# A change to a kernel

A Trainium2 kernel in raw Bass. Each change is traced through the code before it is run; then its result is given, and at the end why.

## The inputs

From the reference program:

~~~python
D_MODEL = 1024
BATCH = 1
SEQ = 128
DEPTH = 2
DEC_BATCH = 1
DEC_SEQ = 512
PAST_LEN = 128
GRID_W = 64
BLOCK = 128
WINDOW = 128
ATTN_HEADS = 8
KV_HEADS = 2
GROUP = ATTN_HEADS // KV_HEADS
HEAD_DIM = 64
D_ATTN = ATTN_HEADS * HEAD_DIM
D_ATTN_IN = D_ATTN + 2 * KV_HEADS * HEAD_DIM
RWKV_HEADS = 8
RWKV_HEAD_DIM = 64
D_RWKV = RWKV_HEADS * RWKV_HEAD_DIM
LORA_W = 64
LORA_A = 64
LORA_G = 128
D_RWKV_IN = 3 * D_RWKV + 2 * LORA_W + 2 * LORA_A + LORA_G
D_IN_AB = D_ATTN_IN + D_RWKV_IN
SHIFT_WIDTH = 3
ROPE_BASE = 10000.0
D_CONV = D_MODEL
CONV_WIDTH = 31
PEER_HEADS = 8
N_KEYS = 128
N_EXPERTS = N_KEYS * N_KEYS
D_QUERY = 256
PEER_TOPK = 16
N_EVEN = (DEPTH + 1) // 2
N_ODD = DEPTH // 2
RMS_EPS = 1e-6
LN_EPS = 1e-5
GN_EPS = 64e-5
kernel_name = 'hybrid_diffusion_prefix_trunk_step'
~~~

The reference program's inputs, by name, type and shape:

~~~text
x_prompt: float32 [1, 128, 1024]
x_sample: float32 [1, 512, 1024]
cache_k: float32 [1, 1, 128, 2, 64]
cache_v: float32 [1, 1, 128, 2, 64]
state_rwkv: float32 [1, 1, 2, 8, 64, 64]
c: float32 [1, 1024]
c_ctx: float32 [1024]
mod_w: float32 [2, 1024, 6144]
mod_b: float32 [2, 6144]
norm_g: float32 [2, 2, 1024]
ab_w_in: float32 [1, 1024, 2688]
ab_w_out: float32 [1, 1024, 1024]
ab_sink: float32 [1, 8]
ab_shift_w: float32 [1, 3, 1920]
ab_k_k: float32 [1, 512]
ab_k_a: float32 [1, 512]
ab_r_k: float32 [1, 512]
ab_w0: float32 [1, 2, 512]
ab_w2: float32 [1, 2, 64, 512]
ab_a0: float32 [1, 2, 512]
ab_a2: float32 [1, 2, 64, 512]
ab_g2: float32 [1, 128, 512]
ab_gn_g: float32 [1, 512]
ab_gn_b: float32 [1, 512]
cv_w_pw1: float32 [1, 1024, 2048]
cv_b_pw1: float32 [1, 2048]
cv_w_dw: float32 [1, 31, 1024]
cv_b_dw: float32 [1, 1024]
cv_ln_g: float32 [1, 1024]
cv_ln_b: float32 [1, 1024]
cv_w_pw2: float32 [1, 1024, 1024]
cv_b_pw2: float32 [1, 1024]
peer_w_q: float32 [2, 1024, 2048]
peer_keys: float32 [2, 2, 8, 128, 128]
peer_u: float32 [2, 16384, 1024]
peer_v: float32 [2, 16384, 1024]
final_g: float32 [1024]
~~~

## The kernel

This version passes the check below. Parts that the changes do not touch are left out, as marked.

~~~python
from contextlib import ExitStack
import numpy as np
import concourse.bass as bass
from concourse import mybir
F32 = mybir.dt.float32
U32 = mybir.dt.uint32
ALU = mybir.AluOpType
ACT = mybir.ActivationFunctionType
AXX = mybir.AxisListType.X
P = 128
D = 1024
KD = D // P
T_CTX, T_LAT = 128, 512
T = T_CTX + T_LAT
NT = T // P
DEPTH = 2
HEADS, KV, HD = 8, 2, 64
D_ATTN = HEADS * HD
D_AIN = D_ATTN + 2 * KV * HD
D_RW = 512
NCC = D_RW // P
# ... lines 22 to 24 left out
PH, NKEY, TOPK = 8, 128, 16
NEXP = NKEY * NKEY
GRID_W = 64
CH = 64
NEG = -1.0e30
LOW = -3.0e38
SQ = 384
# ... lines 32 to 100 left out
    def step(ins, wait=True):
# ... lines 102 to 107 left out
def phase_modulation(K):
    nc, io = K.nc, K.io
    NCH = 6 * D // 512
    RING = 4
    with ExitStack() as mem:
        sb = lambda n, s, d=F32: mem.enter_context(nc.sbuf_tensor(n, s, d))
# ... lines 114 to 117 left out
        rows = sb("mod_rows", [2, DEPTH, 6, D])
        normg = sb("mod_normg", [2, DEPTH, 2, D])
        ps = mem.enter_context(nc.psum_tensor("mod_ps", [P, 8, 512], F32))
# ... lines 121 to 125 left out
        with nc.Block() as block:
# ... lines 127 to 160 left out
            def _(dve):
# ... lines 162 to 164 left out
                for layer in range(DEPTH):
                    with dve.Fori(0, NCH // RING) as i:
                        for r in range(RING):
                            dve.wait_ge(chunk_done, i * RING + (layer * NCH + r + 1 + RING))
                            cols = bass.ds((i * RING + (layer * NCH + r)) * 512, 512)
# ... lines 170 to 177 left out
def phase_norm(K, layer, site, h, hT):
# ... lines 179 to 181 left out
    with ExitStack() as mem:
        sb = lambda n, s, d=F32: mem.enter_context(nc.sbuf_tensor(tag + n, s, d))
        rows = sb("rows", [P, 2, 2, D])
# ... lines 185 to 188 left out
        ps = mem.enter_context(nc.psum_tensor(tag + "ps", [P, 8, 512], F32))
        rows_in, squares, mean_done, root_done = K.sem(tag + "rows_in"), K.sem(tag + "squares"), K.sem(tag + "mean"), K.sem(tag + "root")
        rstd_done, scaled, h_done, turned, hT_done = (K.sem(tag + n) for n in ("rstd", "scaled", "h_done", "turned", "hT_done"))
        with nc.Block() as block:
# ... lines 193 to 222 left out
            def _(pe):
                for t in range(NT):
                    pe.wait_ge(h_done, t + 1)
                    for b in range(2):
# ... lines 227 to 229 left out
                        for k in range(4):
                            last = nc.tensor.transpose(ps[:, n % 8, k * P:(k + 1) * P], h[:, t, (4 * b + k) * P:(4 * b + k + 1) * P], ident[:])
                        last.then_inc(turned, 1)
def phase_experts(K, layer, h, hT, yacc):
# ... lines 234 to 236 left out
    R = 8
    G = TOPK
    PAIR = [0, 1, 2, 0, 1]
    QCHUNK = {0: 0, 2: 1}
    with ExitStack() as mem:
        sb = lambda n, s, d=F32: mem.enter_context(nc.sbuf_tensor(tag + n, s, d))
# ... lines 243 to 272 left out
        ps = mem.enter_context(nc.psum_tensor(tag + "ps", [P, 4, D], F32))
# ... lines 274 to 281 left out
        carried = K.sem(tag + "carried")
# ... lines 283 to 289 left out
        after = lambda hd, t: (hd + (t + 2) // NT, (t + 2) % NT)
        pair_of = lambda hd, a: 3 if not isinstance(hd, int) or hd > 1 else 3 - a
        with nc.Block() as block:
# ... lines 293 to 300 left out
            def _(pool):
# ... lines 302 to 326 left out
                def rows(hd):
# ... lines 328 to 345 left out
            def _(dve):
                def choosing(hd, t):
# ... lines 348 to 361 left out
                    V = nc.vector
# ... lines 363 to 431 left out
                def weigh(hd, t):
                    n = at(hd, t)
                    dve.wait_ge(gelu_ready, n + 1)
                    nc.vector.tensor_tensor(wgt[:, t, :], gelu[:, t, :], gate[:, bass.ds(n * G, G)], ALU.mult).then_inc(wgt_ready, 1)
# ... lines 436 to 451 left out
                dve.sem_inc(u_used, R)
# ... lines 453 to 470 left out
            def _(act):
# ... lines 472 to 484 left out
                def copy_queries(hd, a):
                    act.wait_ge(q_done, hd * 2 + (a + 3))
                    nc.scalar.copy(qT[:], ps[:, pair_of(hd, a), SQ:1024]).then_inc(q_copied, 1)
# ... lines 488 to 496 left out
                for b in range(4):
                    act.wait_ge(keys_turned, b + 1)
                    nc.scalar.copy(keysT[:, 4 * b:4 * b + 4, :].rearrange("p c n -> p (c n)"), ps[:, b, 0:512]).then_inc(keysT_done, 1)
# ... lines 500 to 511 left out
            def _(pe):
                def queries(hd, a):
# ... lines 514 to 519 left out
                    for k in range(KD):
                        nc.tensor.matmul(ps[:, b, SQ:512], wring[:, a, k, :], hT[:, k, 0:T_CTX], start=(k == 0), stop=(k == KD - 1))
                        last = nc.tensor.matmul(ps[:, b, 512:1024], wring[:, a, k, :], hT[:, k, T_CTX:T], start=(k == 0), stop=(k == KD - 1))
                    last.then_inc(q_done, 1)
                def score(hd, a):
                    pe.wait_ge(q_copied, hd * 2 + (a + 1))
                    for t in range(NT):
                        last = nc.tensor.matmul(ps[:, pair_of(hd, a), SQ + t * P:SQ + (t + 1) * P], qT[:, t * P:(t + 1) * P],
                                                keysT[:, bass.ds(hd * 2 + a, 1), :].rearrange("p a n -> p (a n)"), start=True, stop=True)
                    last.then_inc(s_done, 1)
# ... lines 530 to 542 left out
                pe.sem_inc(q_done, 2)
                pe.sem_inc(v_used, R)
                pe.wait_ge(keys_in, 16)
                for b in range(4):
                    for j in range(4):
                        c = 4 * b + j
                        last = nc.tensor.transpose(ps[:, b, j * P:(j + 1) * P], keys[:, (c % 2) * PH + c // 2, :], ident[:])
                    last.then_inc(keys_turned, 1)
# ... lines 551 to 560 left out
def phase_gate_add(K, layer, site, y, tag):
    nc = K.nc
    with ExitStack() as mem:
        rows = mem.enter_context(nc.sbuf_tensor(tag + "rows", [P, 2, D], F32))
        rows_in, gated, added = K.sem(tag + "rows_in"), K.sem(tag + "gated"), K.sem(tag + "added")
        with nc.Block() as block:
# ... lines 567 to 571 left out
            def _(dve):
                dve.wait_ge(rows_in, 32)
                nc.vector.tensor_tensor(y[:, 0, :], y[:, 0, :], rows[:, 0, :], ALU.mult).then_inc(gated, 1)
                nc.vector.tensor_tensor(y[:, 1:NT, :], y[:, 1:NT, :], rows[:, 1, :].unsqueeze(1).to_broadcast([P, NT - 1, D]), ALU.mult).then_inc(gated, 1)
# ... lines 576 to 581 left out
        sb = lambda n, s: mem.enter_context(nc.sbuf_tensor(f"peer{layer}_{n}", s, F32))
# ... lines 583 to 596 left out
def phase_vectors(K):
    nc, io = K.nc, K.io
    with ExitStack() as mem:
        rows = mem.enter_context(nc.sbuf_tensor("vec_rows", [P, 3, P], F32))
        ps = mem.enter_context(nc.psum_tensor("vec_ps", [P, 3, P], F32))
        rows_in, cleared, turned, copied = K.sem("vec_rows_in"), K.sem("vec_cleared"), K.sem("vec_turned"), K.sem("vec_copied")
        with nc.Block() as block:
            @block.sync
            def _(sp):
# ... lines 606 to 612 left out
                for j in range(2):
                    sp.dma_start(rows[0:TAP_ROWS, 1 + j, :], taps[j]).then_inc(rows_in, 16)
            @block.vector
            def _(dve):
                nc.vector.memset(rows[:], 0.0).then_inc(cleared, 1)
# ... lines 618 to 622 left out
            def _(pe):
                pe.wait_ge(rows_in, 16 * (len(VEC_ROWS) + 2))
                for j in range(3):
                    last = nc.tensor.transpose(ps[:, j, :], rows[:, j, :], K.ident[:])
                last.then_inc(turned, 1)
def phase_inproj(K, hT, qT, kT, vT, u):
# ... lines 629 to 633 left out
    with ExitStack() as mem:
        wring = mem.enter_context(nc.sbuf_tensor("in_wring", [P, RING, KD, P], F32))
        pad = mem.enter_context(nc.sbuf_tensor("in_pad", [P, RING, PAD], F32))
        ps = mem.enter_context(nc.psum_tensor("in_ps", [P, RING, 1024], F32))
# ... lines 638 to 641 left out
        with nc.Block() as block:
            @block.sync
            def _(sp):
# ... lines 645 to 652 left out
                with sp.Fori(0, (NB - NA) // RING) as i:
                    for r in range(RING):
                        sp.wait_ge(block_done, i * RING + (NA + r + 1))
                        sp.dma_start(wring[:, r], w[:, :, bass.ds(i * RING * P + (NA + r) * P, P)]).then_inc(w_in[r], 16)
            @block.tensor
            def _(pe):
                def project(r):
                    for k in range(KD):
                        nc.tensor.matmul(ps[:, r, SQ:512], wring[:, r, k, :], hT[:, k, 0:T_CTX], start=(k == 0), stop=(k == KD - 1))
                        last = nc.tensor.matmul(ps[:, r, 512:1024], wring[:, r, k, :], hT[:, k, T_CTX:T], start=(k == 0), stop=(k == KD - 1))
                    last.then_inc(block_done, 1)
                pe.sem_inc(block_done, RING)
# ... lines 665 to 674 left out
            def _(act):
                act.sem_inc(copied, RING)
# ... lines 677 to 680 left out
                with act.Fori(0, (NB - NA) // RING) as i:
                    for r in range(RING):
# ... lines 683 to 685 left out
                        nc.scalar.copy(pad[:, r, T_CTX + 3:T + 3], ps[:, r, 512:1024]).then_inc(copied, 1)
            @block.vector
            def _(dve):
                nc.vector.memset(pad[:], 0.0).then_inc(padded, RING)
                with dve.Fori(0, (NB - NA) // RING) as i:
                    for r in range(RING):
                        dve.wait_ge(copied, i * RING + (RING + NA + r + 1))
                        for tap in range(3):
                            for n, (c, width, start) in enumerate(segs):
                                dst = u[:, bass.ds(i * RING + r, 1), c:c + width].rearrange("p a t -> p (a t)")
                                src = pad[:, r, start + tap:start + tap + width]
# ... lines 697 to 704 left out
                        dve.sem_inc(padded, 1)
def phase_attention(K, qT, kT, vT, mixT):
    nc, io, ident = K.nc, K.io, K.ident
    with ExitStack() as mem:
        sb = lambda n, s, d=F32: mem.enter_context(nc.sbuf_tensor("at_" + n, s, d))
        rope, perm, mask = sb("rope", [P, 2, T_LAT]), sb("perm", [P, P]), sb("mask", [P, 7 * P])
# ... lines 711 to 716 left out
        ps_t = mem.enter_context(nc.psum_tensor("at_ps_t", [P, 2, 512], F32))
        ps_o = mem.enter_context(nc.psum_tensor("at_ps_o", [P, 2, 512], F32))
# ... lines 719 to 722 left out
        blocks = [(4, [0]), (4, [None, 1, 2]), (0, [None, 1, 2, 3]), (0, [None, 2, 3, 4]), (0, [None, 3, 4])]
        items = [(t, c, g) for t in range(NT) for c in range(4) for g in range(2)]
        with nc.Block() as block:
            @block.sync
            def _(sp):
# ... lines 728 to 731 left out
                sp.dma_start(mask[:], K.const["amask"]).then_inc(const_in, 16)
# ... lines 733 to 738 left out
            def _(pe):
                for n in range(NT + 1):
                    src = vT[:, n * P:(n + 1) * P] if n < NT else kT[:, 0:P]
                    last = nc.tensor.transpose(ps_t[:, n // 4, (n % 4) * P:(n % 4 + 1) * P], src, ident[:])
                    if n == 3:
                        last.then_inc(kv_turned, 1)
                pe.wait_ge(const_in, 96)
                nc.tensor.transpose(ps_t[:, 1, 2 * P:3 * P], kctx[:], ident[:]).then_inc(kv_turned, 1)
                for n in range(5):
                    if n >= 2:
                        pe.wait_ge(rot_step, 3 * (n - 1))
                    src = qT[:, n, T_CTX:T] if n < 4 else kT[:, T_CTX:T]
                    nc.tensor.matmul(ps_s[:, n % 2, :], perm[:], src, start=True, stop=True).then_inc(rot_done, 1)
                def scores(n):
# ... lines 753 to 755 left out
                    rows = slice(g * HD, (g + 1) * HD)
# ... lines 757 to 765 left out
                def turn(n):
# ... lines 767 to 769 left out
                    for b in range(len(blocks[items[n][0]][1])):
                        last = nc.tensor.transpose(ps_t[:, n % 2, b * P:(b + 1) * P], s[:, n % 2, b * P:(b + 1) * P], ident[:])
                    last.then_inc(p_turned, 1)
                def weigh(n):
# ... lines 774 to 778 left out
                    for b, kt in enumerate(tiles):
                        v = vctx[:, g * HD:(g + 1) * HD] if kt is None else kvtok[:, kt, g * HD:(g + 1) * HD]
                        last = nc.tensor.matmul(ps_o[g * HD:(g + 1) * HD, t % 2, c * P:(c + 1) * P], v, pT[:, n % 2, b * P:(b + 1) * P],
                                                start=(b == 0), stop=(b == len(tiles) - 1))
                    last.then_inc(o_done, 1)
# ... lines 784 to 794 left out
            def _(dve):
                dve.wait_ge(const_in, 96)
                for n in range(5):
# ... lines 798 to 806 left out
                    nc.vector.sem_inc(rot_step, 1)
# ... lines 808 to 827 left out
            def _(act):
                act.wait_ge(kv_turned, 1)
                nc.scalar.copy(kvtok[:, 0:4, :].rearrange("p t c -> p (t c)"), ps_t[:, 0, :]).then_inc(kv_copied, 1)
                act.wait_ge(kv_turned, 2)
                nc.scalar.copy(kvtok[:, 4:6, :].rearrange("p t c -> p (t c)"), ps_t[:, 1, 0:2 * P]).then_inc(kv_copied, 1)
                nc.scalar.copy(kcT[:], ps_t[:, 1, 2 * P:3 * P]).then_inc(kv_copied, 1)
                def copy_p(n):
                    width = len(blocks[items[n][0]][1]) * P
# ... lines 836 to 838 left out
                    nc.scalar.copy(pT[:, n % 2, 0:width], ps_t[:, n % 2, 0:width]).then_inc(p_copied, 1)
                def copy_o(t):
                    act.wait_ge(o_done, 8 * (t + 1))
                    nc.scalar.copy(mixT[:, 0:4, t * P:(t + 1) * P], ps_o[:, t % 2, :].rearrange("p (c q) -> p c q", c=4)).then_inc(o_copied, 1)
                N = len(items)
                for n in range(N):
                    t, c, g = items[n]
                    p, width = n % 2, len(blocks[t][1]) * P
# ... lines 847 to 858 left out
def phase_scan_prep(K, u, q1, q2, k1, k2, pc, mixT):
    nc, io = K.nc, K.io
    NCK = T // CH
    N = 2 * NCC
    with ExitStack() as mem:
        sb = lambda n, s, d=F32: mem.enter_context(nc.sbuf_tensor("sp_" + n, s, d))
        w2, a2, g2 = sb("w2", [P, D_RW]), sb("a2", [P, D_RW]), sb("g2", [P, D_RW])
        hsum, reset = sb("hsum", [P, P]), sb("reset", [P, T])
        oneka, rkh = sb("oneka", [P, NCC]), sb("rkh", [P, NCC])
        nrm, kt, ktsum = (sb(n, [P, T]) for n in ("nrm", "kt", "ktsum"))
        kh, a, ld, cs, ce, en = (sb(n, [P, 2, T]) for n in ("kh", "a", "ld", "cs", "ce", "en"))
        ps = mem.enter_context(nc.psum_tensor("sp_ps", [P, 4, 1024], F32))
        S = {n: K.sem("sp_" + n) for n in ("par_in", "own", "lora_done", "kk_done", "sq_done", "n2_done", "root_done",
                                           "z_done", "az_done", "sig_done", "a_done", "c_ready", "exps_done", "ops_done",
                                           "g_done", "g_copied", "bonus_prod", "bonus_sum", "bonus_read", "kh_done")}
        RATE = float(np.exp(-0.5))
        vcol = lambda name, j: K.vec[:, VEC[name] + j:VEC[name] + j + 1]
        with nc.Block() as block:
# ... lines 877 to 884 left out
            def _(pe):
                def gates(n):
                    cols, rows = slice(n // 2 * P, (n // 2 + 1) * P), slice(64 * (n % 2), 64 * (n % 2) + 64)
# ... lines 888 to 890 left out
                    mm640(nc, ps, 1, w2[rows, cols], u[rows, 12, :]).then_inc(S["z_done"], 1)
                    mm640(nc, ps, 2, a2[rows, cols], u[rows, 13, :]).then_inc(S["az_done"], 1)
# ... lines 893 to 903 left out
                for n in range(N):
# ... lines 905 to 907 left out
                    if d == 0:
                        if cc + 1 < NCC:
# ... lines 910 to 916 left out
                bonus(NCC - 1)
            @block.scalar
            def _(act):
# ... lines 920 to 938 left out
                for n in range(N):
# ... lines 940 to 945 left out
                    nc.scalar.activation(q2[:, d, cc, :], cs[:, p, :], ACT.Exp, scale=-RATE).then_inc(S["exps_done"], 1)
                    if d == 0:
                        if cc + 1 < NCC:
                            root(cc + 1)
                    else:
                        act.wait_ge(S["g_done"], cc + 1)
                        nc.scalar.copy(mixT[:, 4 + cc, :], ps[:, 3, SQ:1024]).then_inc(S["g_copied"], 1)
            @block.vector
            def _(dve):
# ... lines 955 to 964 left out
                def decays(n):
# ... lines 966 to 970 left out
                    else:
                        c3, e3 = (b[:, p, :].rearrange("p (n c) -> p n c", c=CH) for b in (cs, ce))
                        step(nc.vector.tensor_tensor(e3, c3[:, :, CH - 1:CH].to_broadcast([P, NCK, CH]), c3, ALU.subtract))
                        nc.vector.tensor_tensor(cs[:, p, :], ce[:, p, :], ld[:, p, :], ALU.add).then_inc(S["c_ready"], 1)
                def operands(n):
# ... lines 976 to 983 left out
                    last = CH - 1 if d == 0 else 0
                    step(nc.vector.tensor_copy(pc[:, :, d, cc], q2[:, d, cc, :].rearrange("p (n c) -> p n c", c=CH)[:, :, last]), False)
                    step(nc.vector.tensor_tensor(k1[:, d, cc, :], a[:, p, :], en[:, p, :], ALU.mult), False)
                    step(nc.vector.tensor_tensor(k2[:, d, cc, :], kd[:], en[:, p, :], ALU.mult), False)
                    step(nc.vector.tensor_tensor(q1[:, d, cc, :], kh[:, cc % 2, :], ce[:, p, :], ALU.mult))
                    nc.vector.tensor_tensor(q2[:, d, cc, :], q2[:, d, cc, :], r, ALU.mult).then_inc(S["ops_done"], 1)
# ... lines 990 to 993 left out
                step(nc.vector.tensor_scalar(oneka[:], K.vec[:, VEC["ab_k_a"]:VEC["ab_k_a"] + NCC], -1.0, 1.0, ALU.mult, ALU.add), False)
                step(nc.vector.tensor_scalar(rkh[:], K.vec[:, VEC["ab_r_k"]:VEC["ab_r_k"] + NCC], 0.5, None, ALU.mult))
                scaled_keys(0)
                dve.wait_ge(S["par_in"], 80)
                unit_keys(0)
                decays(0)
                for n in range(N):
                    cc, d = n // 2, n % 2
                    if cc + 1 < NCC:
                        if d == 0:
                            scaled_keys(cc + 1)
                        else:
                            unit_keys(cc + 1)
                    if n + 1 < N:
                        decays(n + 1)
                    operands(n)
                    if d == 0:
                        if cc:
                            bonus(cc - 1)
                    else:
                        dve.wait_ge(S["ops_done"], n + 1)
                        step(nc.vector.tensor_tensor(ktsum[:], ktsum[:], kt[:], ALU.add))
                        nc.vector.scalar_tensor_tensor(kt[:], ktsum[:], rkh[:, cc:cc + 1], rkv(cc)[0], ALU.mult, ALU.mult).then_inc(S["bonus_prod"], 1)
                bonus(NCC - 1)
def phase_scan(K, tag, first, chunks, u, q1, q2, k1, k2, pc, state_in, state_out):
# ... lines 1019 to 1036 stand in the diff
        state_ready, state_turned, state_sent = (K.sem(f"sc{tag}_" + n) for n in ("state_ready", "state_turned", "state_sent"))
        pool_done, pe_done, act_done, dve_done = ([K.sem(f"sc{tag}_{e}{g}") for g in range(G)] for e in ("pool", "pe", "act", "dve"))
        LM = (1 + LEVELS) * 2 * G * CH // 2
        masks_set = K.sem(f"sc{tag}_masks_set")
# ... lines 1041 to 1049 stand in the diff
        after_pool = lambda eng, g, i, k: eng.wait_ge(pool_done[g], i * POOL_N + (POOL_N + k))
        start = lambda g, i: i * CH + first if g == 0 else i * (-CH) + (first + (chunks - 1) * CH)
        number = lambda g, i: i + first // CH if g == 0 else i * -1 + (first // CH + chunks - 1)
        with nc.Block() as block:
            def state_rows(dram, d, e):
                return dram[0, 0, d].rearrange("(c e) v k -> e v c k", e=2)[e]
            @block.sync
            def _(sp):
                sp.dma_start(smask[:].rearrange("p a g c -> p (a g c)"), K.const["scanmask"]).then_inc(const_in, 16)
                for n, buf in enumerate((AA, BD)):
                    sp.dma_start(buf[:].rearrange("p g w c t -> p (g w c t)")[:, 0:LM], K.const["levmask"][:, n * LM:(n + 1) * LM]).then_inc(const_in, 16)
                sp.dma_start(eye[:], K.const["eye64"]).then_inc(const_in, 16)
                if state_in is not None:
                    for d in range(G):
                        for e in range(2):
                            sp.dma_start(Sn[64 * e:64 * e + 64, d], state_rows(state_in, d, e)).then_inc(const_in, 16)
                if state_out is not None:
                    sp.wait_ge(state_sent, 1)
                    for d in range(G):
                        for e in range(2):
                            sp.dma_start(state_rows(state_out, d, e), W[64 * e:64 * e + 64, d]).then_inc(state_done, 16)
                    sp.wait_ge(state_done, 64)
            N_CONST = 64 + (64 if state_in is not None else 0)
            @block.gpsimd
            def _(pool):
# ... lines 1075 to 1093 stand in the diff
                    if n_chunk is not None:
                        pe.sem_inc(carried, 1)
                    for c in range(NCC):
                        for e in range(2):
                            rows = slice(64 * e, 64 * e + 64)
                            for n, (l, m) in enumerate(terms):
# ... lines 1100 to 1105 stand in the diff
                    for g in range(G):
                        for c in range(NCC):
                            for e in range(2):
                                rows = slice(64 * e, 64 * e + 64)
                                last = nc.tensor.matmul(region(g, 0)[rows, c, :], Sn[rows, g, c, :], eye[rows], start=True, stop=True)
                    last.then_inc(state_turned, 1)
                for g in range(G):
                    pe.sem_inc(pe_done[g], PE_N)
                pe.wait_ge(state_ready, 1)
                with pe.Fori(0, chunks) as i:
# ... lines 1116 to 1131 stand in the diff
                    for g in range(G):
                        after_dve(pe, g, i, DVE_S)
                        heads(g, 4, (q1c, S), (BT, V))
                    for g in range(G):
                        after_act(pe, g, i, ACT_W + 1)
                        heads(g, 6, (XT, W))
                    for g in range(G):
                        after_act(pe, g, i, ACT_W + 2)
                        heads(g, 0, (S, q2c), (V, DT), (U, ET))
                        heads(g, 2, (k2T, V), (k1T, U), n_chunk=None)
                if state_out is not None:
                    for g in range(G):
                        pe.wait_ge(dve_done[g], DVE_N * (chunks + 1))
                        pe.wait_ge(act_done[g], ACT_N * (chunks + 1))
                        for c in range(NCC):
                            for e in range(2):
                                rows = slice(64 * e, 64 * e + 64)
                                last = nc.tensor.matmul(region(g, 0)[rows, c, :], S[rows, g, c, :], eye[rows], start=True, stop=True)
                    last.then_inc(state_turned, 1)
            @block.scalar
            def _(act):
                act.wait_ge(const_in, N_CONST)
                for g in range(G):
# ... lines 1155 to 1166 stand in the diff
                        nc.scalar.copy(W[:, g], region(g, 4)).then_inc(act_done[g], 1)
                    for g in range(G):
                        after_pe(act, g, i, PE_W + 2)
# ... lines 1170 to 1176 stand in the diff
                    nc.scalar.copy(W[:], ps[:, :, 0, 0]).then_inc(state_sent, 1)
            @block.vector
            def _(dve):
                dve.wait_ge(const_in, N_CONST)
# ... lines 1181 to 1187 stand in the diff
                    dve.wait_ge(state_turned, 1)
                    nc.vector.tensor_copy(S[:], ps[:, :, 0, 0]).then_inc(state_ready, 1)
                for g in range(G):
                    dve.sem_inc(dve_done[g], DVE_N)
# ... lines 1192 to 1218 stand in the diff
                        after_dve(dve, g, i, DVE_S + 1)
                        nc.vector.tensor_tensor(S[:, g], Sn[:, g], pcc[:, g].unsqueeze(2).to_broadcast([P, NCC, CH]), ALU.mult).then_inc(dve_done[g], 1)
def phase_scan_out(K, u, q2, mixT):
    nc = K.nc
    with ExitStack() as mem:
        sb = lambda n, s, d=F32: mem.enter_context(nc.sbuf_tensor("so_" + n, s, d))
        hmean = sb("hmean", [P, P])
        y, sq, sd = sb("y", [P, NCC, T]), sb("sq", [P, NCC, T]), sb("sd", [P, NCC, T])
        ps = mem.enter_context(nc.psum_tensor("so_ps", [P, 4, 1024], F32))
        S = {n: K.sem("so_" + n) for n in ("hsum_in", "own", "mean_const", "y_done", "mean_done", "centred", "squared", "var_done", "root_done")}
        with nc.Block() as block:
            @block.sync
            def _(sp):
                sp.dma_start(hmean[:], K.const["headsum"]).then_inc(S["hsum_in"], 16)
            @block.tensor
            def _(pe):
                pe.wait_ge(S["mean_const"], 1)
                for cc in range(NCC):
                    pe.wait_ge(S["y_done"], cc + 1)
                    if cc >= 2:
                        pe.wait_ge(S["centred"], cc - 1)
                    mm640(nc, ps, cc % 2, hmean[:], y[:, cc, :]).then_inc(S["mean_done"], 1)
                for cc in range(NCC):
                    pe.wait_ge(S["squared"], cc + 1)
                    if cc >= 2:
                        pe.wait_ge(S["root_done"], cc - 1)
                    mm640(nc, ps, 2 + cc % 2, hmean[:], sq[:, cc, :]).then_inc(S["var_done"], 1)
            @block.scalar
            def _(act):
                for cc in range(NCC):
                    act.wait_ge(S["centred"], cc + 1)
                    nc.scalar.activation(sq[:, cc, :], y[:, cc, :], ACT.Square).then_inc(S["squared"], 1)
                for cc in range(NCC):
# ... lines 1252 to 1254 left out
            def _(dve):
# ... lines 1256 to 1258 left out
                for cc in range(NCC):
                    nc.vector.tensor_tensor(y[:, cc, :], q2[:, 0, cc, :], q2[:, 1, cc, :], ALU.add).then_inc(S["y_done"], 1)
                for cc in range(NCC):
                    dve.wait_ge(S["mean_done"], cc + 1)
                    nc.vector.tensor_tensor(y[:, cc, :], y[:, cc, :], ps[:, cc % 2, SQ:1024], ALU.subtract).then_inc(S["centred"], 1)
                for cc in range(NCC):
# ... lines 1265 to 1272 left out
def phase_outproj(K, tag, srcT, load_w, w_total, layer, bias=None):
    nc = K.nc
    with ExitStack() as mem:
        sb = lambda n, s, d=F32: mem.enter_context(nc.sbuf_tensor(tag + n, s, d))
        w = sb("w", [P, KD, D])
        rows = sb("rows", [P, 2, D])
        brow = sb("brow", [P, D])
        y = sb("y", [P, NT, D])
        ps = mem.enter_context(nc.psum_tensor(tag + "ps", [P, 4, D], F32))
        w_in, rows_in, y_done, own = (K.sem(tag + n) for n in ("w_in", "rows_in", "y_done", "own"))
        gated = K.sem(tag + "gated")
        with nc.Block() as block:
            @block.sync
            def _(sp):
                load_w(sp, w, w_in)
                for s in range(2):
                    load_row(sp, K, rows[:, s, :], s, layer, 2, rows_in)
                if bias is not None:
                    sp.dma_start(brow[:], bias.partition_broadcast(P)).then_inc(rows_in, 16)
            @block.tensor
            def _(pe):
                pe.wait_ge(w_in, w_total)
                for t in range(NT):
                    if t >= 4:
                        pe.wait_ge(gated, t - 3)
                    for half in range(2):
                        for k in range(KD):
                            last = nc.tensor.matmul(ps[:, t % 4, half * 512:(half + 1) * 512], srcT[:, k, t * P:(t + 1) * P],
                                                    w[:, k, half * 512:(half + 1) * 512], start=(k == 0), stop=(k == KD - 1))
                    last.then_inc(y_done, 1)
            @block.vector
            def _(dve):
                step = chain_on(dve, own)
                dve.wait_ge(rows_in, 32 if bias is None else 48)
                for t in range(NT):
                    dve.wait_ge(y_done, t + 1)
                    if bias is None:
                        nc.vector.tensor_tensor(y[:, t, :], ps[:, t % 4, :], rows[:, min(t, 1), :], ALU.mult).then_inc(gated, 1)
                        dve.wait_ge(gated, t + 1)
                    else:
                        nc.vector.tensor_tensor(y[:, t, :], ps[:, t % 4, :], brow[:], ALU.add).then_inc(gated, 1)
                        dve.wait_ge(gated, t + 1)
                        step(nc.vector.tensor_tensor(y[:, t, :], y[:, t, :], rows[:, min(t, 1), :], ALU.mult))
# ... lines 1316 to 1324 left out
def phase_mixer_even(K):
    nc = K.nc
    with ExitStack() as mem:
        sb = lambda s, n, shape: s.enter_context(nc.sbuf_tensor("ev_" + n, shape, F32))
        mixT = sb(mem, "mixT", [P, KD, T])
        with ExitStack() as mixing:
# ... lines 1331 to 1340 left out
            q1, q2, k1, k2 = (sb(mixing, n, [P, 2, NCC, T]) for n in ("q1", "q2", "k1", "k2"))
            pc = sb(mixing, "pc", [P, T // CH, 2, NCC])
            phase_scan_prep(K, u, q1, q2, k1, k2, pc, mixT)
            phase_scan(K, "p", 0, T_CTX // CH, u, q1, q2, k1, k2, pc, None, K.outs[4])
            phase_scan(K, "l", T_CTX, T_LAT // CH, u, q1, q2, k1, k2, pc, K.io["state_rwkv"], None)
            phase_scan_out(K, u, q2, mixT)
# ... lines 1347 to 1349 left out
def phase_glu(K, hT, glu):
    nc, io = K.nc, K.io
    RING = 2
    with ExitStack() as mem:
        wring = mem.enter_context(nc.sbuf_tensor("gl_wring", [P, RING, 2, KD, P], F32))
        sg = mem.enter_context(nc.sbuf_tensor("gl_sg", [P, RING, T], F32))
        ps = mem.enter_context(nc.psum_tensor("gl_ps", [P, 2 * RING, 1024], F32))
# ... lines 1357 to 1360 left out
        with nc.Block() as block:
            @block.sync
            def _(sp):
                with sp.Fori(0, KD // RING) as i:
                    for r in range(RING):
                        sp.wait_ge(block_done, i * RING + (r + 1))
                        for a in range(2):
                            sp.dma_start(wring[:, r, a], w[:, :, bass.ds(i * RING * P + (r * P + a * D), P)]).then_inc(w_in[r], 16)
            @block.tensor
            def _(pe):
                pe.sem_inc(block_done, RING)
                with pe.Fori(0, KD // RING) as i:
                    for r in range(RING):
                        pe.wait_ge(w_in[r], i * 32 + 32)
                        pe.wait_ge(glu_done, i * RING + (r + 1))
                        for a in range(2):
                            for k in range(KD):
                                nc.tensor.matmul(ps[:, 2 * r + a, SQ:512], wring[:, r, a, k, :], hT[:, k, 0:T_CTX], start=(k == 0), stop=(k == KD - 1))
                                last = nc.tensor.matmul(ps[:, 2 * r + a, 512:1024], wring[:, r, a, k, :], hT[:, k, T_CTX:T], start=(k == 0), stop=(k == KD - 1))
                        last.then_inc(block_done, 1)
            @block.scalar
            def _(act):
                with act.Fori(0, KD // RING) as i:
                    for r in range(RING):
                        act.wait_ge(block_done, i * RING + (RING + r + 1))
                        act.wait_ge(glu_done, i * RING + (r + 1))
                        nc.scalar.activation(sg[:, r, :], ps[:, 2 * r + 1, SQ:1024], ACT.Sigmoid,
                                             bias=K.vec[:, bass.ds(i * RING + (bias + KD + r), 1)]).then_inc(sig_done, 1)
            @block.vector
            def _(dve):
                nc.vector.memset(glu[:], 0.0).then_inc(glu_done, RING)
                dve.wait_ge(glu_done, RING)
                with dve.Fori(0, KD // RING) as i:
                    for r in range(RING):
                        dve.wait_ge(sig_done, i * RING + (r + 1))
                        for n, (c, width, start) in enumerate(CSEGS):
                            ins = nc.vector.scalar_tensor_tensor(
                                glu[:, bass.ds(i * RING + r, 1), start + PADC:start + PADC + width].rearrange("p a t -> p (a t)"),
                                ps[:, 2 * r, SQ + c:SQ + c + width], K.vec[:, bass.ds(i * RING + (bias + r), 1)], sg[:, r, c:c + width], ALU.add, ALU.mult)
                        ins.then_inc(glu_done, 1)
def phase_depthwise(K, glu, cv):
    nc = K.nc
    NPE, RING = 3, 8
    with ExitStack() as mem:
        diag = mem.enter_context(nc.sbuf_tensor("dw_diag", [P, RING, P], F32))
        ps = mem.enter_context(nc.psum_tensor("dw_ps", [P, NPE, 1024], F32))
        diag_ready, tap_done, block_out, own = (K.sem("dw_" + n) for n in ("diag_ready", "tap_done", "block_out", "own"))
        tap_col = lambda w, c: K.vec[:, VEC_DW + w * KD + c:VEC_DW + w * KD + c + 1]
        with nc.Block() as block:
# ... lines 1410 to 1431 left out
            def _(dve):
                with dve.Fori(0, KD - NPE) as i:
                    for w in range(CONVW):
                        for n, (c, width, start) in enumerate(CSEGS):
                            dst = cv[:, bass.ds(i + NPE, 1), c:c + width].rearrange("p a t -> p (a t)")
                            src = glu[:, bass.ds(i + NPE, 1), start + w:start + w + width].rearrange("p a t -> p (a t)")
# ... lines 1438 to 1444 left out
def phase_conv_norm(K, cv):
    nc = K.nc
    with ExitStack() as mem:
        sb = lambda n, s, d=F32: mem.enter_context(nc.sbuf_tensor("cn_" + n, s, d))
# ... lines 1449 to 1451 left out
        ps = mem.enter_context(nc.psum_tensor("cn_ps", [P, 2, 1024], F32))
        S = {n: K.sem("cn_" + n) for n in ("mean_const", "mean_done", "centred", "squared", "var_done", "root_done", "inverted", "scaled", "out")}
        with nc.Block() as block:
            @block.tensor
            def _(pe):
                pe.wait_ge(S["mean_const"], 1)
                for b, src, ready in ((0, cv, None), (1, sq, S["squared"])):
                    for k in range(KD):
# ... lines 1460 to 1462 left out
                        last = nc.tensor.matmul(ps[:, b, 512:1024], mean[:], src[:, k, T_CTX:T], start=(k == 0), stop=(k == KD - 1))
                    last.then_inc(S["mean_done"] if b == 0 else S["var_done"], 1)
# ... lines 1465 to 1493 left out
        sb = lambda s, n, shape: s.enter_context(nc.sbuf_tensor("od_" + n, shape, F32))
# ... lines 1495 to 1507 left out
        sb = lambda n, s: mem.enter_context(nc.sbuf_tensor("fin_" + n, s, F32))
# ... lines 1509 to 1548 left out
        sb = lambda n, s, d=F32: stack.enter_context(nc.sbuf_tensor(n, s, d))
# ... lines 1550 to 1589 left out
~~~

## The check

Each version is built for the chip and then run in the instruction-level simulator with its race detector on. The run must end, and the outputs must be finite and agree with the reference within bounds. A version can fail by a data race, a semaphore race, a deadlock, NaN or inf, wrong values, a read of memory that it has not written, or a refusal by the build. The simulator fills memory that was never written with NaN and refuses most reads of bytes that still belong to an earlier tile. The race detector takes semaphore waits and drains, with what follows from them, as order. Queue order serves between TensorE's matmuls and transposes, except in the row-tile case below; on another engine it does not order a compute instruction's write after an earlier compute instruction's read, whatever the distance. It also counts as data races, when nothing orders them, two engines on one PSUM bank and 32-partition quadrant, reads included; two matmuls from different row tiles of one tiling mode into one bank and quadrant; and two Pool instructions in which different Q7 cores both read or both write the same 16 partitions, the cores being counted from each operand's start partition. A wait on an engine's compute instruction covers its earlier compute instructions. Most reads of SBUF or PSUM bytes last written under another tensor's name are refused, padding included.

## Change 1, to the kernel above

~~~diff
--- before.py
+++ after.py
@@ -1019,18 +1019,23 @@
     nc = K.nc
     G = 2
     LEVELS = 5
-    PE_N, ACT_N, DVE_N, POOL_N = 8 + 3 * LEVELS - 1 + 4, 2 + LEVELS + 3, 5 + LEVELS + 2, 8
+    PE_N, ACT_N, DVE_N, POOL_N = 6 + 3 * LEVELS - 1 + 4, 3 + LEVELS + 3, 8 + LEVELS + 2, 10
     with ExitStack() as mem:
         sb = lambda n, s=(P, G, NCC, CH), d=F32: mem.enter_context(nc.sbuf_tensor(f"sc{tag}_{n}", list(s), d))
-        q1c, q2c, k1c, k2c, vc = sb("q1c"), sb("q2c"), sb("k1c"), sb("k2c"), sb("vc")
         pair = (P, G, 2, NCC, CH)
+        QQ, k1c = sb("QQ", pair), sb("k1c")
+        q1c, q2c = QQ[:, :, 0], QQ[:, :, 1]
+        blocks = (P, G, NCC, 2, CH)
+        q1b, k1b, k2b, vb = sb("q1b", blocks), sb("k1b", blocks), sb("k2b", blocks), sb("vb", blocks)
         AA, BD, XX = sb("AA", pair), sb("BD", pair), sb("XX", pair)
         A, AT, BT, DT, X, XT = (b[:, :, w] for b in (AA, BD, XX) for w in range(2))
-        ET, V, k1T, k2T = sb("ET"), sb("V"), sb("k1T"), sb("k2T")
-        M, W, U, S, Sn = sb("M"), sb("W"), sb("U"), sb("S"), sb("Sn")
+        ET, k1T, k2T = sb("ET"), sb("k1T"), sb("k2T")
+        M, U, S = sb("M"), sb("U"), sb("S")
+        W, Sn = A, M
         pcc = sb("pcc", (P, G, NCC))
-        eye = sb("eye", (P, CH))
-        smask = sb("smask", (P, 5, G, CH))
+        smask = u[:, 12, :].rearrange("p (a g c) -> p a g c", a=5, g=G)
+        eye = u[:, 13, 0:CH]
+        V = u[:, 14, 0:G * NCC * CH].rearrange("p (g c t) -> p g c t", g=G, c=NCC)
         lmask = sb("lmask", (P, 1 + LEVELS, 2, G, CH), mybir.dt.uint8)
         ps = mem.enter_context(nc.psum_tensor(f"sc{tag}_ps", [P, G, 4, 2, NCC, CH], F32))
         const_in = K.sem(f"sc{tag}_const_in")
@@ -1041,9 +1046,9 @@
         carried = K.sem(f"sc{tag}_carried")
         state_done = K.sem(f"sc{tag}_state_done")
         region = lambda g, r: ps[:, g, r // 2, r % 2]
-        PE_W = 8 + 3 * LEVELS - 1
-        ACT_W = 2 + LEVELS
-        DVE_S = 5 + LEVELS
+        PE_W = 6 + 3 * LEVELS - 1
+        ACT_W = 3 + LEVELS
+        DVE_S = 8 + LEVELS
         after_pe = lambda eng, g, i, k: eng.wait_ge(pe_done[g], i * PE_N + (PE_N + k))
         after_act = lambda eng, g, i, k: eng.wait_ge(act_done[g], i * ACT_N + (ACT_N + k))
         after_dve = lambda eng, g, i, k: eng.wait_ge(dve_done[g], i * DVE_N + (DVE_N + k))
@@ -1075,19 +1080,27 @@
                 pool.wait_ge(const_in, N_CONST)
                 for g in range(G):
                     pool.sem_inc(pool_done[g], POOL_N)
+                pool.wait_ge(masks_set, 6)
                 with pool.Fori(0, chunks) as i:
                     for g in range(G):
-                        cols, num = bass.ds(start(g, i), CH), number(g, i)
-                        after_pe(pool, g, i, -PE_N + PE_W + 3)
-                        nc.gpsimd.tensor_copy(k1c[:, g], k1[:, g, :, cols]).then_inc(pool_done[g], 1)
-                        nc.gpsimd.tensor_copy(k2c[:, g], k2[:, g, :, cols]).then_inc(pool_done[g], 1)
-                        nc.gpsimd.tensor_copy(q1c[:, g], q1[:, g, :, cols]).then_inc(pool_done[g], 1)
-                        nc.gpsimd.tensor_copy(q2c[:, g], q2[:, g, :, cols]).then_inc(pool_done[g], 1)
-                        nc.gpsimd.tensor_copy(vc[:, g], u[:, 8:12, cols]).then_inc(pool_done[g], 1)
+                        cols = bass.ds(start(g, i), CH)
+                        after_pe(pool, g, i, -PE_N + 6)
+                        for both in range(G):
+                            after_pool(pool, both, i, 0 if both >= g else 8)
+                        pool.sem_inc(carried, 1)
+                        for buf, src in ((vb, u[:, 8:12]), (k1b, k1[:, g]), (k2b, k2[:, g]), (q1b, q1[:, g])):
+                            for e in range(2):
+                                rows = slice(64 * e, 64 * e + 64)
+                                nc.gpsimd.tensor_copy(buf[rows, g, :, e, :], src[rows, :, cols]).then_inc(pool_done[g], 1)
+                    for g in range(G):
+                        for both in range(G):
+                            after_pool(pool, both, i, 8)
+                        pool.sem_inc(carried, 1)
+                        nc.gpsimd.tensor_copy(k1c[:, g], k1[:, g, :, bass.ds(start(g, i), CH)]).then_inc(pool_done[g], 1)
+                    for g in range(G):
                         after_dve(pool, g, i, 0)
-                        nc.gpsimd.tensor_copy(pcc[:, g], pc[:, bass.ds(num, 1), g, :].rearrange("p a c -> p (a c)")).then_inc(pool_done[g], 1)
-                        for buf in (X, XT):
-                            nc.gpsimd.tensor_copy(buf[:, g], eye[:].unsqueeze(1).to_broadcast([P, NCC, CH])).then_inc(pool_done[g], 1)
+                        pool.sem_inc(carried, 1)
+                        nc.gpsimd.tensor_copy(pcc[:, g], pc[:, bass.ds(number(g, i), 1), g, :].rearrange("p a c -> p (a c)")).then_inc(pool_done[g], 1)
             @block.tensor
             def _(pe):
                 def heads(g, r, *terms, n_chunk=0):
@@ -1100,6 +1113,11 @@
                                 last = nc.tensor.matmul(region(g, r)[rows, c, :], l[rows] if l is eye else l[rows, g, c, :],
                                                         m[rows] if m is eye else m[rows, g, c, :],
                                                         start=(n == 0), stop=(n == len(terms) - 1))
+                    last.then_inc(pe_done[g], 1)
+                def pairs(g, r, b, m):
+                    for c in range(NCC):
+                        last = nc.tensor.matmul(region(g, r)[:, c, :], b[:, g, c].rearrange("p e t -> p (e t)"),
+                                                m[:] if m is eye else m[:, g, c, :], start=True, stop=True)
                     last.then_inc(pe_done[g], 1)
                 pe.wait_ge(const_in, N_CONST)
                 if state_in is not None:
@@ -1116,16 +1134,23 @@
                     for g in range(G):
                         after_act(pe, g, i, 0)
                         after_dve(pe, g, i, 0)
-                        after_pool(pe, g, i, 5)
-                        heads(g, 0, (q1c, k1c))
-                        for r, term in enumerate(((k1c, q1c), (k2c, q1c), (k2c, q2c), (k1c, q2c), (vc, eye), (k1c, eye), (k2c, eye))):
-                            heads(g, 1 + r, term, n_chunk=None)
+                        after_pool(pe, g, i, 9)
+                        pe.sem_inc(carried, 1)
+                        for r, b, m in ((5, vb, eye), (6, k1b, eye), (7, k2b, eye), (4, q1b, k1c)):
+                            pairs(g, r, b, m)
+                        after_dve(pe, g, i, 2)
+                        pe.sem_inc(carried, 1)
+                        for bank, b in enumerate((k1b, k2b)):
+                            for c in range(NCC):
+                                last = nc.tensor.matmul(ps[:, g, bank, :, c, :], b[:, g, c].rearrange("p e t -> p (e t)"), QQ[:, g, :, c, :],
+                                                        start=True, stop=True)
+                            last.then_inc(pe_done[g], 1)
                     for l in range(LEVELS):
                         for g in range(G):
-                            after_dve(pe, g, i, 5 + l)
+                            after_dve(pe, g, i, 8 + l)
                             heads(g, 0, (AT, X))
                         for g in range(G):
-                            after_act(pe, g, i, 2 + l + 1)
+                            after_act(pe, g, i, 3 + l + 1)
                             heads(g, 3, (M, XT))
                             if l < LEVELS - 1:
                                 heads(g, 2, (XT, M), n_chunk=None)
@@ -1155,12 +1180,15 @@
                     act.sem_inc(act_done[g], ACT_N)
                 with act.Fori(0, chunks) as i:
                     for g in range(G):
+                        after_pe(act, g, i, -PE_N + PE_W + 2)
+                        nc.scalar.copy(XX[:, g], eye[:].unsqueeze(1).unsqueeze(1).to_broadcast([P, 2, NCC, CH])).then_inc(act_done[g], 1)
+                    for g in range(G):
                         for k, (buf, scale) in enumerate(((k1T, -1.0), (k2T, 1.0))):
-                            after_pe(act, g, i, 8)
+                            after_pe(act, g, i, 3)
                             nc.scalar.activation(buf[:, g], region(g, 6 + k), ACT.Copy, scale=scale).then_inc(act_done[g], 1)
                     for l in range(LEVELS):
                         for g in range(G):
-                            after_pe(act, g, i, 8 + 3 * l + 1)
+                            after_pe(act, g, i, 6 + 3 * l + 1)
                             nc.scalar.copy(M[:, g], region(g, 0)).then_inc(act_done[g], 1)
                     for g in range(G):
                         after_pe(act, g, i, PE_W + 1)
@@ -1170,7 +1198,7 @@
                         nc.scalar.copy(U[:, g], region(g, 6)).then_inc(act_done[g], 1)
                     for g in range(G):
                         after_pe(act, g, i, PE_W + 3)
-                        after_pool(act, g, i, 4)
+                        after_dve(act, g, i, 2)
                         nc.scalar.copy(q2[:, g, :, bass.ds(start(g, i), CH)], region(g, 0)).then_inc(act_done[g], 1)
                 if state_out is not None:
                     act.wait_ge(state_turned, 1)
@@ -1181,7 +1209,9 @@
                 for n, buf in enumerate((AA, BD)):
                     nc.vector.tensor_copy(lmask[:].rearrange("p l w g c -> p (l w g c)")[:, n * LM:(n + 1) * LM],
                                           buf[:].rearrange("p g w c t -> p (g w c t)")[:, 0:LM]).then_inc(masks_set, 1)
-                dve.wait_ge(masks_set, 2)
+                for buf in (q1b, k1b, k2b, vb):
+                    nc.vector.memset(buf[:], 0.0).then_inc(masks_set, 1)
+                dve.wait_ge(masks_set, 6)
                 if state_in is None:
                     nc.vector.memset(S[:], 0.0).then_inc(state_ready, 1)
                 else:
@@ -1192,27 +1222,34 @@
                 dve.wait_ge(state_ready, 1)
                 with dve.Fori(0, chunks) as i:
                     for g in range(G):
-                        both = lambda b: ps[:, g, b]
-                        for k, buf in enumerate((AA, BD)):
-                            after_pe(dve, g, i, 2 * k + 2)
-                            nc.vector.tensor_tensor(buf[:, g], both(k), smask[:, 2 * k:2 * k + 2, g].unsqueeze(2).to_broadcast([P, 2, NCC, CH]),
-                                                    ALU.mult).then_inc(dve_done[g], 1)
+                        after_pe(dve, g, i, -PE_N + PE_W + 3)
+                        dve.sem_inc(carried, 1)
+                        for buf, src in ((q1c, q1), (q2c, q2)):
+                            nc.vector.tensor_copy(buf[:, g], src[:, g, :, bass.ds(start(g, i), CH)]).then_inc(dve_done[g], 1)
+                    for g in range(G):
+                        mask = lambda k: smask[:, k, g].unsqueeze(1).to_broadcast([P, NCC, CH])
+                        after_pe(dve, g, i, 4)
+                        nc.vector.tensor_tensor(A[:, g], region(g, 4), mask(0), ALU.mult).then_inc(dve_done[g], 1)
+                        nc.vector.tensor_copy(V[:, g], region(g, 5)).then_inc(dve_done[g], 1)
+                        after_pe(dve, g, i, 5)
+                        nc.vector.tensor_tensor(AT[:, g], region(g, 0), mask(1), ALU.mult).then_inc(dve_done[g], 1)
+                        nc.vector.tensor_tensor(ET[:, g], region(g, 1), mask(4), ALU.mult).then_inc(dve_done[g], 1)
                         after_pe(dve, g, i, 6)
-                        nc.vector.tensor_tensor(ET[:, g], region(g, 4), smask[:, 4, g].unsqueeze(1).to_broadcast([P, NCC, CH]), ALU.mult).then_inc(dve_done[g], 1)
-                        nc.vector.tensor_copy(V[:, g], region(g, 5)).then_inc(dve_done[g], 1)
-                        after_pool(dve, g, i, 8)
-                        after_dve(dve, g, i, 1)
+                        nc.vector.tensor_tensor(BD[:, g], ps[:, g, 1], smask[:, 2:4, g].unsqueeze(2).to_broadcast([P, 2, NCC, CH]),
+                                                ALU.mult).then_inc(dve_done[g], 1)
+                        after_act(dve, g, i, 1)
+                        after_dve(dve, g, i, 5)
                         dve.sem_inc(carried, 1)
                         nc.vector.copy_predicated(XX[:, g], lmask[:, 0, :, g].unsqueeze(2).to_broadcast([P, 2, NCC, CH]), AA[:, g]).then_inc(dve_done[g], 1)
                     for l in range(LEVELS):
                         for g in range(G):
                             last = l == LEVELS - 1
-                            after_pe(dve, g, i, 8 + 3 * l + (2 if last else 3))
-                            after_dve(dve, g, i, 5 + l)
+                            after_pe(dve, g, i, 6 + 3 * l + (2 if last else 3))
+                            after_dve(dve, g, i, 8 + l)
                             dve.sem_inc(carried, 1)
-                            some = slice(1, 2) if last else slice(0, 2)
-                            nc.vector.copy_predicated(XX[:, g, some], lmask[:, l + 1, some, g].unsqueeze(2).to_broadcast([P, 2 - last, NCC, CH]),
-                                                      ps[:, g, 1, some]).then_inc(dve_done[g], 1)
+                            both = slice(1, 2) if last else slice(0, 2)
+                            nc.vector.copy_predicated(XX[:, g, both], lmask[:, l + 1, both, g].unsqueeze(2).to_broadcast([P, 2 - last, NCC, CH]),
+                                                      ps[:, g, 1, both]).then_inc(dve_done[g], 1)
                     for g in range(G):
                         after_pe(dve, g, i, PE_W + 4)
                         nc.vector.tensor_tensor(Sn[:, g], S[:, g], region(g, 2), ALU.add).then_inc(dve_done[g], 1)
~~~

### Trace

1. Hunks in order.
- Hunk 1: new counts PE_N=6+14+4=24, ACT_N=3+5+3=11, DVE_N=8+5+2=15, POOL_N=10. QQ replaces q1c/q2c, and block buffers q1b, k1b, k2b, vb arrive. W aliases A and Sn aliases M. smask, eye and V move into `u` blocks 12 to 14.
- Hunk 2: PE_W=20, ACT_W=8, DVE_S=13.
- Hunk 3 (pool): waits masks_set 6, does 8 half-partition copies per g, then k1c, then pcc.
- Hunk 4: `pairs`, full-array matmuls.
- Hunk 5 (PE loop): regions 5, 6, 7, 4, then banks 0 and 1. Level waits are renumbered.
- Hunk 6 (ACT): writes XX from eye; k1T/k2T after PE 3.
- Hunk 7 (ACT): the q2 write-back waits for DVE 2 instead of pool 4.
- Hunk 8 (DVE): four memsets, masks_set 6.
- Hunk 9 (DVE): QQ copies, A, V, AT, ET, BD, predicated copies. The `after_pool(dve, g, i, 8)` wait is gone.

2. Do the increments match the constants? PE per g: 4 pairs, 2 banks, 3·4+2=14 in the levels, then 21, 22, 23, 24. ACT: XX 1, k1T 2, k2T 3, five M copies 4 to 8, W 9, U 10, q2 11. DVE: q1c 1, q2c 2, A 3, V 4, AT 5, ET 6, BD 7, XX 8, levels 9 to 13, Sn 14, S 15. Pool: 1 to 8 halves, 9 k1c, 10 pcc. All four agree with the constants.

3. Do the aliases in `u` fit, and who writes them? smask needs 5·2·64=640 elements, which is T. V needs 2·4·64=512, and eye needs 64. The DMAs write smask and eye, with N_CONST=64 or 128 still equal to 16 per DMA. PE, ACT and DVE wait for it. Blocks 12 and 13 feed `w2` and `a2` in the prep phase, which is an earlier Block. V is written by DVE 4 in each trip before PE reads it, since PE 21 waits for DVE 13.

4. Does W=A collide? A is written by DVE 3 and read by DVE 8 through AA. ACT writes W after PE 21, which waited for DVE 13. PE 22 reads W. The next A write waits for PE 4 of the next trip, which PE finishes after its 22. In the `state_out` case, the final W copy comes after state_turned, and PE waits for every DVE and ACT increment before that. No overlap remains.

5. Does Sn=M collide? state_in lands in M, PE transposes it, and the loops of PE and DVE begin only after state_ready. In a trip, M is last read by PE 20 at the latest. DVE writes Sn after PE 24, and S (DVE 15) reads it. ACT's next M copy waits for PE 7, which waits for DVE 8 of the next trip. That comes after DVE 15, which the line `after_dve(pe, g, i, 0)` covers.

6. Are the products the right ones? `buf[rows, g, :, e, :]` fills the diagonal half for each e, and the memset zeroes the rest. Row (e,t) of a pair product therefore sums only over the partitions of e. Region 4 is q1ᵀk1 (A). Bank 0 halves are k1ᵀq1 (AT) and k1ᵀq2 (ET). Bank 1 halves are k2ᵀq1 and k2ᵀq2 (BD). The masks 0, 1, 4 and 2:4 match. Shapes are K=128, M=128 and N=64 or 128, inside one 2 KiB bank.

7. Can two engines meet in one bank? ACT reads bank 3 after PE 3, while PE goes on to bank 2. DVE reads bank 2 after PE 4, while PE goes to banks 0 and 1. DVE reads bank 0 after PE 5, while PE writes bank 1. DVE reads bank 1 after PE 6. PE's next write is bank 0 for this g, behind DVE 8. DVE's level reads follow PE 9, 12, 15, 18 and 20. The banks stay apart.

8. Pool cores: an e=1 copy starts at partition 64, so core 0 serves 64 to 79, where a full copy uses core 4. The Trainium skill, in its GPSIMD engine reference, says consecutive Pool instructions are no barrier between cores. Full to half: trip i waits for both semaphores at 10i+10 before g=0, covering last trip's pcc. Half to full: k1c waits for both at 8. Halves among themselves touch either 0 to 63 or 64 to 127 with the same cores 0 to 3. This is closed by the `for both in range(G)` waits.

9. Are block buffers overwritten early? In trip 1 the pool waits for pe_done ≥ 24+6=30, which is PE 6 of trip 0. All reads of vb, k1b, k2b, q1b and k1c are finished by then. The zeros are ordered by `pool.wait_ge(masks_set, 6)`. QQ is rewritten after PE 23 of the previous trip, its last q2c read.

10. XX: ACT overwrites it after PE 22 of the previous trip, the last XT read, and DVE 13 preceded PE 21. DVE 8 waits for ACT 1 and DVE 5. The q2 write-back waits for DVE 2, so q2c has already been taken. Both replacements hold.

11. The removed `after_pool(dve, g, i, 8)` covered three pool writes: pcc (6th), X and XT. X and XT are now covered by ACT 1. What covers pcc? Its writer is pool instruction 10: `nc.gpsimd.tensor_copy(pcc[:, g], ...)`. Its reader is DVE 15: `nc.vector.tensor_tensor(S[:, g], Sn[:, g], pcc[:, g]...)`. The waits before the reader are `after_pe(dve, g, i, PE_W + 4)` and `after_dve(dve, g, i, DVE_S + 1)`. DVE has no pool wait in the loop.

12. Does an indirect path exist? PE's only pool wait is `after_pool(pe, g, i, 9)`. In trip 0 that is pool_done ≥ 19, reached by k1c. Both pcc copies come after both k1c copies in pool order, giving the value 20, so neither g's wait includes its pcc. ACT no longer waits for the pool at all. `carried` is incremented but not waited on in the printed loop. The pool's own wait for 10 at the start of trip 1 reaches PE only in trip 1, after S of trip 0 has been issued by DVE. In a middle trip and the last trip the same gap of one stands.

13. The reverse direction is ordered: the pcc write waits `after_dve(pool, g, i, 0)`, all 15 of the previous trip. Only the read after the write lacks an edge. In time, pcc is a tiny copy and S lies behind all the levels, so the value read would probably be right. That does not supply order for a detector that counts only waits and drains.

14. Deadlock: the pool's 1 to 9 need PE 6 of the previous trip, pcc needs the previous trip's DVE 15, and PE needs pool 9. The chain runs forward. Space: the scan tensors grow from 45,344 to 48,672 bytes. The phase total cannot be formed from the printed lines, but the growth is about 3 KiB.

15. Weighing: counts, aliases, products, banks and Pool core order hold. The removed pool wait leaves pcc's write by the pool unordered with its read by DVE in the same trip, on every trip and every schedule. NaN or a wrong state would need the pool to be very late, so it ranks behind. The forecast is a reported data race on pcc.

Verdict before the run: it fails with a data race (chance of passing: 4 in 100).

### Result

The version failed with a data race.

~~~text
RaceCondition: Single-core race (core 0)
READ(scp_pcc) without proper synchronization with prior op WRITE(scp_pcc) which is Pool instruction #23, but this READ is only synchronized with Pool instructions through #22.
Prior Instruction I-2913 :  PL TensorCopy out=[dt.float32@scp_pcc_set:[[8, 128], [1, 4]]] in=[dt.float32@ev_pc_set:R[Pool_tmp_2918][[80, 128], [1, 4]]]  update:S[scp_pool0]++1
Current Instruction I-3728 : DVE TensorTensor wait:S[scp_dve0]>=R[DVE_tmp_3725] out=[dt.float32@scp_S_set:[[512, 128], [1, 256]]] in=[dt.float32@scp_M_set:[[512, 128], [1, 256]], dt.float32@scp_pcc_set:[[8, 128], [1, 4], [0, 64]]] op=AluOpType.mult  update:S[scp_dve0]++1
~~~

## Trying a fix

Steps 11 and 12 found this fault. Pool instruction #23 (I-2913) is the `pcc` write, tenth increment of `scp_pool0`; DVE's I-3728 is the `S` product, synchronized through #22 only. The repair supplies DVE a wait for Pool count 10, placed at that only reader.

~~~diff
--- before.py
+++ after.py
@@ -1254,4 +1254,5 @@
                         after_pe(dve, g, i, PE_W + 4)
                         nc.vector.tensor_tensor(Sn[:, g], S[:, g], region(g, 2), ALU.add).then_inc(dve_done[g], 1)
+                        after_pool(dve, g, i, 10)
                         after_dve(dve, g, i, DVE_S + 1)
                         nc.vector.tensor_tensor(S[:, g], Sn[:, g], pcc[:, g].unsqueeze(2).to_broadcast([P, NCC, CH]), ALU.mult).then_inc(dve_done[g], 1)
~~~

The wait needs `pool_done[g]` at 10i + 20, which the `pcc` copy of the same trip supplies. That copy waits only for the previous trip's DVE 15, so no cycle closes. The next trip's first Pool increment waits for the same count, so it cannot race the new wait. No space or count changes. Two waits before one instruction already occur on ACT. The main risk is a second fault hidden behind this one. Chance of passing: 86 in 100.

The patched version passed the check.

The run confirms the repair in the simulator; the patched version was not run on a chip. The patch cures the fault: `after_pool(dve, g, i, 10)` asks for the count that the `pcc` copy itself raises, and no less would do. It keeps the whole change and gives up only the freedom to start the `S` product before that copy. The printed code shows no other reader of `pcc` to mend.

## Why change 1 failed

The deciding rule, that a read must be synchronized with the prior write, comes from the message. Before the change, `after_pool(dve, g, i, 8)` stood ahead of the first `copy_predicated` and supplied it. The Trainium skill's architecture overview calls unsynced concurrent access to the same memory a real hazard. Without the wait, nothing in the code keeps a chip from reading the previous trip's decay or, in the first trip, bytes that the copy has not written (inferred; not run).

The trace in hindsight. The forecast was right, by the real cause, and steps 11 and 12 decided it. The wait "for 10" at the start of trip 1 in step 12 is to be read as a wait for the tenth increment of trip 0, which is the semaphore value 20. Recounting gives 24, 11, 15 and 10 increments per trip for each `g`, and 48,672 bytes against 45,344, as the trace has them. The patched version keeps the aliases, bank order and Pool core order of steps 3 to 10 and passes, which settles those doubts for the simulator. The trace named no second fault.

To carry over. When a wait is removed or replaced, list every access the old wait ordered, including small writes read much later. For each, compare the increment it raises with the highest value the later access still waits for, directly or through another engine.
